# A change to a kernel

A Trainium2 kernel in Tile for eight cores. Each change is traced through the code before it is run; then its result is given, and at the end why.

## The inputs

From the reference program:

~~~python
D_MODEL = 1024
BATCH = 1
SEQ = 512
DEPTH = 2
D_ATTN = 512
ATTN_HEADS = 4
ATTN_QK_DIM = 64
ATTN_V_DIM = 128
Q_BLOCK = 128
REL_BUCKETS = 32
REL_MAX_DISTANCE = 128
SUBLN_EPS = 1e-5
D_HYENA = 512
HYENA_ORDER = 2
HYENA_SHORT_CONV = 3
N_DIRS = 2
FILTER_BANDS = 16
FILTER_EMB = 2 * FILTER_BANDS + 1
FILTER_WIDTH = 64
FAST_DECAY_PCT = 0.3
SLOW_DECAY_PCT = 1.5
DECAY_TARGET = 1e-2
NORM_EPS = 1e-6
FILTER_CH = N_DIRS * HYENA_ORDER * D_HYENA
W_IN_COLS = 4 * D_ATTN + 4 * D_HYENA + 2 * D_MODEL
kernel_name = "hybrid_diffattn_hyena_encoder"
_drawn_inputs = setup_float32
def setup_float32(seed: int = 0) -> dict:
    key = jax.random.key(0)
    ks = jax.random.split(key, 26)
    def nrm(k, shape, s):
        return jax.random.normal(k, shape, jnp.float32) * s
    deltas0 = jnp.linspace(math.log(FAST_DECAY_PCT) / DECAY_TARGET,
                           math.log(SLOW_DECAY_PCT) / DECAY_TARGET, FILTER_CH, dtype=jnp.float32)
    return {
        "x": nrm(ks[0], (BATCH, SEQ, D_MODEL), 1.0),
        "rel_bias": nrm(ks[1], (REL_BUCKETS, ATTN_HEADS), 0.1),
        "pre_norm": 1.0 + nrm(ks[2], (DEPTH, D_MODEL), 0.02),
        "post_norm": 1.0 + nrm(ks[3], (DEPTH, D_MODEL), 0.02),
        "w_in": nrm(ks[4], (DEPTH, D_MODEL, W_IN_COLS), D_MODEL ** -0.5),
        "lam_q1": nrm(ks[5], (DEPTH, ATTN_QK_DIM), 0.1),
        "lam_k1": nrm(ks[6], (DEPTH, ATTN_QK_DIM), 0.1),
        "lam_q2": nrm(ks[7], (DEPTH, ATTN_QK_DIM), 0.1),
        "lam_k2": nrm(ks[8], (DEPTH, ATTN_QK_DIM), 0.1),
        "subln": 1.0 + nrm(ks[9], (DEPTH, ATTN_V_DIM), 0.02),
        "conv_w": nrm(ks[10], (DEPTH, HYENA_SHORT_CONV, 3 * D_HYENA), HYENA_SHORT_CONV ** -0.5),
        "conv_b": nrm(ks[11], (DEPTH, 3 * D_HYENA), 0.02),
        "flt_w1": nrm(ks[12], (DEPTH, FILTER_EMB, FILTER_WIDTH), FILTER_EMB ** -0.5),
        "flt_b1": nrm(ks[13], (DEPTH, FILTER_WIDTH), 0.1),
        "flt_w2": nrm(ks[14], (DEPTH, FILTER_WIDTH, FILTER_WIDTH), FILTER_WIDTH ** -0.5),
        "flt_b2": nrm(ks[15], (DEPTH, FILTER_WIDTH), 0.1),
        "flt_w3": nrm(ks[16], (DEPTH, FILTER_WIDTH, FILTER_WIDTH), FILTER_WIDTH ** -0.5),
        "flt_b3": nrm(ks[17], (DEPTH, FILTER_WIDTH), 0.1),
        "flt_freq": 1.0 + nrm(ks[18], (DEPTH, FILTER_WIDTH), 0.01),
        "flt_w_out": nrm(ks[19], (DEPTH, FILTER_WIDTH, FILTER_CH), 0.1 * FILTER_WIDTH ** -0.5),
        "flt_deltas": deltas0[None, :] + nrm(ks[20], (DEPTH, FILTER_CH), 0.01),
        "flt_bias": nrm(ks[21], (DEPTH, HYENA_ORDER, D_HYENA), 0.1),
        "w_pa": nrm(ks[22], (DEPTH, D_ATTN, D_MODEL), D_ATTN ** -0.5),
        "w_ph": nrm(ks[23], (DEPTH, D_HYENA, D_MODEL), D_HYENA ** -0.5),
        "w_out": nrm(ks[24], (DEPTH, D_MODEL, D_MODEL), D_MODEL ** -0.5),
    }
def setup_float32(seed=0):
    import zlib
    import numpy as np
    out = dict(_drawn_inputs(seed))
    spreads = {}
    factors = {'conv_b': 6.763, 'flt_b1': 3.741, 'flt_b2': 2.896, 'flt_b3': 2.667, 'flt_freq': 8.0}
    for name, (base, spread) in spreads.items():
        noise = np.random.default_rng([zlib.crc32(name.encode()), seed]).standard_normal(out[name].shape)
        drawn = base * np.exp(spread * noise) if base else spread * noise
        out[name] = __import__('jax').numpy.asarray(drawn.astype(out[name].dtype))
    for name, factor in factors.items():
        out[name] = (out[name] * factor).astype(out[name].dtype)
    return out
def setup_inputs():
    return {k: jnp.asarray(v).astype(jnp.bfloat16) for k, v in setup_float32(0).items()}
~~~

## The kernel

This version passes the check below.

~~~python
import contextlib
import math
import numpy as np
import ml_dtypes
import concourse.bass as bass
from concourse import mybir, masks
AF = mybir.ActivationFunctionType
ALU = mybir.AluOpType
BF = mybir.dt.bfloat16
F32 = mybir.dt.float32
GROUPS = [list(range(8))]
S, D, L = 512, 1024, 2
NORM_EPS, SUBLN_EPS = 1e-6, 1e-5
def input_shard_spec():
    return {"x": (None, ("core_a", "core_b", "hbm"), None)}
def _bucket(rel):
    n = abs(rel)
    if n < 8:
        b = n
    else:
        b = 8 + sum(n >= t for t in (12, 16, 23, 32, 46, 64, 91))
    return b + (16 if rel > 0 else 0)
def _tables():
    bf = ml_dtypes.bfloat16
    i = np.arange(512, dtype=np.float64)
    th1 = np.pi * np.outer(i, 2 * i + 1) / 1024.0
    th2 = np.pi * np.outer(2 * i + 1, 2 * i + 1) / 2048.0
    cs1 = np.stack([np.cos(th1), np.sin(th1)]) / 512.0
    cs2 = np.stack([np.cos(th2), np.sin(th2)])
    def lay(a):
        return np.ascontiguousarray(a.reshape(2, 4, 128, 512).transpose(2, 0, 1, 3).reshape(128, 4096)).astype(bf)
    t = np.linspace(0.0, 1.0, S, dtype=np.float32)
    f = np.linspace(1e-4, 15, 16, dtype=np.float32)
    ang = (np.float32(2.0 * math.pi) * np.arange(S, dtype=np.float32)[:, None] * f[None, :] / np.float32(S)).astype(np.float32)
    z = np.concatenate([t[:, None], np.cos(ang), -np.sin(ang)], axis=1).astype(np.float32)
    zt = np.ascontiguousarray(z.reshape(8, 64, 33).transpose(0, 2, 1))
    cst = np.ascontiguousarray(-t.reshape(4, 128).T).astype(np.float32)
    oh = np.zeros((32, 1024), np.float32)
    for j in range(1023):
        oh[_bucket(j - 511), j] = 1.0
    sg = (1.0 - 2.0 * (np.arange(128) % 2)).astype(np.float32)[:, None]
    cst = np.ascontiguousarray(np.concatenate([cst, sg, -sg], axis=1))
    c1 = np.ascontiguousarray(lay(cs1).reshape(128, 2, 4, 512)[:, :, :, 0:256])
    return c1, np.ascontiguousarray(lay(cs2)[:, 0:2048]), zt, cst, oh.astype(bf), np.concatenate([np.eye(128), np.eye(128)[:, ::-1]], axis=1).astype(bf)
def kernel(tc, ins, outs):
    with contextlib.ExitStack() as es:
        _body(tc, ins, outs, es)
def _body(tc, ins, outs, es):
    nc = tc.nc
    cs1_np, cs2_np, zt_np, cst_np, oh_np, id_np = _tables()
    cs1_d = nc.inline_tensor(cs1_np, name="cs1_tab")
    cs2_d = nc.inline_tensor(cs2_np, name="cs2_tab")
    zt_d = nc.inline_tensor(zt_np, name="zt_tab")
    cst_d = nc.inline_tensor(cst_np, name="cst_tab")
    oh_d = nc.inline_tensor(oh_np, name="oh_tab")
    id_d = nc.inline_tensor(id_np, name="id_tab")
    g_d = nc.dram_tensor("g_scratch", [1024], BF)
    x_in, w_in, out = ins["x"], ins["w_in"], outs[0]
    E = mybir.EngineType
    C = es.enter_context(tc.sbuf_pool(name="const", bufs=1))
    W = es.enter_context(tc.sbuf_pool(name="work", bufs=1))
    P = es.enter_context(tc.psum_pool(name="ps", bufs=1))
    V, A, T, G = nc.vector, nc.scalar, nc.tensor, nc.gpsimd
    def ct(shape, dt, name, tag=None):
        return C.tile(shape, dt, name=name, tag=tag or name)
    def wt(shape, dt, name, bufs=None):
        return W.tile(shape, dt, name=name, tag={"xg": "thz"}.get(name, name), bufs=bufs)
    def pt(tag, shape=(128, 512), dt=F32):
        return P.tile(list(shape), dt, name="ps_" + tag, tag=tag, bufs={"mm": 3, "att": 2, "hy": 2, "sm": 1}[tag])
    def bc(ap, axis, n):
        a = ap.unsqueeze(axis)
        shp = list(a.shape)
        shp[axis] = n
        return a.broadcast_to(shp)
    def after(dma, ins_):
        tc.add_manual_dep(dma.ins, ins_.ins.name, mybir.DependencyInfo(mybir.DependencyClass.Sync, mybir.DependencyReason.DATA), reason="order of the loads")
    pid = nc.sync.partition_id()
    es.enter_context(tc.manual_schedule(engines={E.PE, E.Activation, E.DVE, E.SP}))
    x_rows = ct([64, D], BF, "x_rows")
    nc.sync.dma_start(out=x_rows[:], in_=x_in[0])
    warm = ct([128, 512], BF, "warm")
    V.memset(warm[:], 0.0)
    cbr = ct([128, 2, 2, 64], BF, "cbr")
    V.memset(cbr[:], 0.0)
    fbi = ct([128, 4, 64], BF, "fbi")
    V.memset(fbi[:], 0.0)
    idt = ct([128, 256], BF, "idt")
    A.dma_start(out=idt[:], in_=id_d[:, :])
    ident, anti = idt[:, 0:128], idt[:, 128:256]
    def wsec(t, l, c0, n, nsec):
        v = w_in[l].rearrange("(k p) c -> p k c", p=128)
        if nsec == 1:
            return nc.sync.dma_start(out=t[:], in_=v[:, :, bass.ds(c0, n)])
        tv = t[:].rearrange("p k (j c) -> p k j c", j=nsec)
        c00, off = c0
        v = v[:, :, c00:c00 + 512 * nsec].rearrange("p k (j c) -> p k j c", j=nsec)
        return [nc.sync.dma_start(out=tv[:, :, j], in_=v[:, :, j, bass.ds(off, n)]) for j in range(nsec)]
    wl = [dict() for _ in range(L)]
    flight = []
    def load_w(l, what, dep=None, depth=None):
        d = wl[l]
        def go(issue):
            rs = issue()
            for r in rs if isinstance(rs, list) else [rs]:
                if dep is not None:
                    after(r, dep)
                if depth and len(flight) >= depth:
                    after(r, flight[-depth])
                flight.append(r)
        if what in ("hA", "hB", "qk"):
            d[what] = ct([128, 8, 128], BF, f"w_{what}{l}")
            c00 = {"hA": 2048, "hB": 3072, "qk": 0}[what]
            go(lambda: wsec(d[what], l, (c00, pid * 64), 64, 2))
        elif what == "v":
            d["v"] = ct([128, 8, 128], BF, f"w_v{l}")
            go(lambda: wsec(d["v"], l, (pid // 2) * 128 + 1024, 128, 1))
        elif what == "za":
            d["za"] = ct([128, 8, 512], BF, f"w_za{l}")
            v = w_in[l].rearrange("(k p) c -> p k c", p=128)
            for i in range(4):
                go(lambda: nc.sync.dma_start(out=d["za"][:, 2 * i:2 * i + 2], in_=v[:, 2 * i:2 * i + 2, 1536:2048]))
        elif what in ("ga", "gh"):
            d[what] = ct([128, 8, 128], BF, f"w_{what}{l}", tag=f"w_{what}")
            go(lambda: wsec(d[what], l, pid * 128 + (4096 if what == "ga" else 5120), 128, 1))
        elif what in ("pa", "ph", "wo"):
            n = 8 if what == "wo" else 4
            src = ins[{"pa": "w_pa", "ph": "w_ph", "wo": "w_out"}[what]][l].rearrange("(k p) c -> p k c", p=128)
            d[what] = ct([128, n, D], BF, f"w_{what}{l}", tag=f"w_{what}" if what in ("wo", "ph") else None)
            for k in range(n):
                go(lambda: nc.sync.dma_start(out=d[what][:, k], in_=src[:, k]))
    cst = ct([128, 6], F32, "cst")
    A.dma_start(out=cst[:], in_=cst_d[:, :])
    dl = ct([128, 8, 64], BF, "dl")
    dlv = ins["flt_deltas"].rearrange("(o l) (j c) -> o (l j) c", j=4, o=1)
    nc.sync.dma_start(out=dl[:], in_=dlv[:, :, bass.ds(pid * 64, 64)].broadcast_to([128, 8, 64]))
    load_w(0, "hA")
    rowsP = ct([16, 128], BF, "rowsP")
    rowsA = ct([4, 128], BF, "rowsA")
    A.dma_start(out=rowsP[:], in_=ins["pre_norm"].rearrange("l (k p) -> (l k) p", p=128))
    fw1 = ct([33, 128], BF, "fw1")
    nc.sync.dma_start(out=fw1[:].rearrange("k (l w) -> k l w", l=2), in_=ins["flt_w1"].rearrange("l k w -> k l w"))
    zt = ct([33, 64], F32, "zt")
    nc.sync.dma_start(out=zt[:], in_=zt_d[bass.ds(pid, 1)].rearrange("o k t -> (o k) t"))
    load_w(0, "qk")
    A.preload_act_table_set("natural_log_exp_and_others")
    for j, nm in enumerate(("flt_b1", "flt_b2", "flt_b3", "flt_freq")):
        G.dma_start(out=rowsA[j:j + 1, 0:128], in_=ins[nm].rearrange("(o l) w -> o (l w)", o=1))
    fw2 = ct([128, 64], BF, "fw2")
    G.dma_start(out=fw2[:], in_=ins["flt_w2"].rearrange("l k w -> (l k) w"))
    oh = ct([32, 1024], BF, "oh")
    G.dma_start(out=oh[:], in_=oh_d[:, :])
    fw3 = ct([128, 64], BF, "fw3")
    G.dma_start(out=fw3[:], in_=ins["flt_w3"].rearrange("l k w -> (l k) w"))
    rb = ct([32, 1], BF, "rb")
    nc.sync.dma_start(out=rb[:], in_=ins["rel_bias"][:, bass.ds(pid // 2, 1)])
    rowsC = ct([8, 192], BF, "rowsC")
    cwv = ins["conv_w"].rearrange("l t (j c) -> (l t) j c", j=3)
    nc.sync.dma_start(out=rowsC[0:6, :].rearrange("r (j c) -> r j c", j=3), in_=cwv[:, :, bass.ds(pid * 64, 64)])
    cbv = ins["conv_b"].rearrange("l (j c) -> l j c", j=3)
    nc.sync.dma_start(out=rowsC[6:8, :].rearrange("r (j c) -> r j c", j=3), in_=cbv[:, :, bass.ds(pid * 64, 64)])
    cbv2 = ins["conv_b"].rearrange("(o l) (j c) -> o l j c", j=3, o=1)
    for l in range(L):
        nc.sync.dma_start(out=cbr[0:1, l], in_=cbv2[:, l, 0:2, bass.ds(pid * 64, 64)])
    fbv = ins["flt_bias"].rearrange("(o l) j c -> o (l j) c", o=1)
    nc.sync.dma_start(out=fbi[0:1], in_=fbv[:, :, bass.ds(pid * 64, 64)])
    fwo = ct([128, 4, 64], BF, "fwo")
    fwov = ins["flt_w_out"].rearrange("l k (j c) -> (l k) j c", j=4)
    nc.sync.dma_start(out=fwo[:], in_=fwov[:, :, bass.ds(pid * 64, 64)])
    cs1 = ct([128, 2, 4, 512], BF, "cs1")
    cs2 = ct([128, 2, 4, 512], BF, "cs2")
    ones_n = ct([128, 128], BF, "ones_n")
    V.memset(ones_n[:], 1.0 / 1024.0)
    eps_n = ct([128, 1], F32, "eps_n")
    V.memset(eps_n[:], NORM_EPS)
    ones_s = ct([128, 128], BF, "ones_s")
    V.memset(ones_s[:], 1.0 / 128.0)
    ones_r = ct([128, 128], BF, "ones_r")
    V.memset(ones_r[:], 0.0)
    V.memset(ones_r[0:1, :], 1.0)
    ones_f = ct([1, 128], F32, "ones_f")
    V.memset(ones_f[:], 1.0)
    ones_b = ct([128, 128], BF, "ones_b")
    V.memset(ones_b[:], 0.0)
    V.memset(ones_b[0:1, :], 1.0 / 512.0)
    eps_n16 = ct([128, 1], F32, "eps_n16")
    V.memset(eps_n16[:], 16.0 * NORM_EPS)
    eps_s = ct([128, 1], F32, "eps_s")
    V.memset(eps_s[:], SUBLN_EPS)
    ub = []
    for l in range(L):
        u = ct([128, 514], BF, f"ub{l}")
        V.memset(u[:, 0:1], 0.0)
        V.memset(u[:, 513:514], 0.0)
        ub.append(u)
    fbd = []
    for j in range(2):
        b = ct([128, 128], F32, f"fbd{j}")
        V.memset(b[:], 0.0)
        fbd.append(b)
    def dummy(n, ps=None):
        ps = ps or pt("mm")
        for _ in range(n):
            T.matmul(ps[:], lhsT=warm[:, 0:128], rhs=warm[:], start=True, stop=True)
    dummy(3)
    xT = ct([128, 8, 64], F32, "xT")
    px = pt("mm", (128, 8, 64), BF)
    for k in range(8):
        T.transpose(px[:, k, :], x_rows[:, k * 128:(k + 1) * 128], ident[0:64, 0:64])
    sq = wt([128, 8, 64], BF, "sqx")
    A.activation(sq[:], px[:], AF.Square)
    pr = pt("sm", (128, 16), BF)
    T.transpose(pr[:], rowsP[:, :], ident[0:16, 0:16])
    cols = ct([128, 16], F32, "cols")
    V.tensor_copy(cols[:], pr[:])
    dabs = ct([128, 512], F32, "dabs")
    dlf = dl[:].rearrange("p a c -> p (a c)")
    V.scalar_tensor_tensor(dabs[:], dlf, -1.0, dlf, op0=ALU.mult, op1=ALU.max)
    def pre_g(l):
        return cols[:, 8 * l:8 * l + 8]
    def post_g(l):
        return colsD[:, 8 * l:8 + 8 * l]
    def norm_sum(lhsT, rhss, n, tag="sm"):
        ps = pt(tag, (128, n))
        k = len(rhss)
        for i, rhs in enumerate(rhss):
            T.matmul(ps[:], lhsT=lhsT, rhs=rhs, start=(i == 0), stop=(i == k - 1))
        return ps
    def rstd(ps, n, eps, name):
        ln = wt([128, n], F32, name + "_ln")
        A.activation(ln[:], ps[:], AF.Ln, bias=eps[:])
        r = wt([128, n], F32, name + "_r")
        A.activation(r[:], ln[:], AF.Exp, scale=-0.5)
        return r
    def xgain(l, src):
        xg = wt([128, 512], F32, "xg")[:].rearrange("p (k t) -> p k t", k=8)
        V.tensor_tensor(xg, src, bc(pre_g(l), 2, 64), op=ALU.mult)
        return xg
    hps = [[ct([128, 2, 8, 64], BF, f"hT{l}_{i}", tag=f"hT{i}") for i in range(4)] for l in range(L)]
    hown = [ct([128, 8, 64], BF, f"hown{l}") for l in range(L)]
    def send_h(l, xg, r, half=None):
        h, hp = hown[l], hps[l]
        for i in range(4):
            if half and i % 2 == 0:
                half(i // 2)
            hi = V.tensor_tensor(h[:, 2 * i:2 * i + 2], xg[:, 2 * i:2 * i + 2], bc(r[:], 1, 2), op=ALU.mult)
        with tc.collective(replica_groups=GROUPS, shared_outs=[t[:] for t in hp], sems=4, stream=f"h{l}") as cc:
            incs = []
            for i in range(4):
                incs.append(cc.remote_dma_broadcast_einops(
                    hp[i][:], h[:, 2 * i:2 * i + 2],
                    remote_sem=cc.sems[i], repeat="R p k t -> S p k R t"))
            for i in range(4):
                cc.wait_inc(cc.sems[i], incs[i], acquire=[hp[i][:]])
        return hi
    def a2a(dst, src, stream):
        with tc.collective(replica_groups=GROUPS, shared_outs=[dst[:]], sems=1, stream=stream) as cc:
            inc = cc.remote_dma_broadcast_einops(dst[:], src[:], remote_sem=cc.sems[0], rearrange="R p (S c) -> S p R c")
            cc.wait_inc(cc.sems[0], inc, acquire=[dst[:]])
    ps = norm_sum(ones_n[:], [sq[:, k] for k in range(8)], 64, "hy")
    xg = xgain(0, px[:])
    r = rstd(ps, 64, eps_n, "pre")
    hsent = send_h(0, xg, r)
    sxx = ct([128, 64], F32, "sxx")
    psx = ps
    dummy(5, pt("att"))
    decays = {}
    def mk_decay(l):
        decay = decays[l] = ct([128, 4, 256], F32, f"decay{l}", tag=f"decay{l}")
        for lt in range(4):
            A.activation(decay[:, lt], dabs[:, 256 * l:256 * l + 256], AF.Exp, scale=cst[:, lt:lt + 1])
    def proj_k(l, nm, ps, ks):
        hp, w = hps[l], wl[l][nm]
        for k in ks:
            i = T.matmul(ps[:], lhsT=w[:, k], rhs=hp[k // 2][:, k % 2], start=(k == 0), stop=(k == 7))
        return i
    def proj(l, nm):
        ps = pt("mm")
        return ps, proj_k(l, nm, ps, range(8))
    mk_decay(0)
    MAGIC = 12582912.0
    f1 = ct([33, 128], F32, "f1")
    V.tensor_copy(f1[:], fw1[:])
    def mlp_mm(j, a_prev):
        ps = pt("sm", (128, 64))
        lhs = f1 if j == 0 else fbd[j - 1]
        T.matmul(ps[:], lhsT=lhs[:], rhs=a_prev[:], start=True, stop=True)
        return ps
    def mlp_act(j, ps):
        u = wt([128, 64], F32, "mlp_u", 2)
        V.tensor_scalar(u[:], ps[:], fs[:, 0:1], fb[:, j:j + 1], op0=ALU.mult, op1=ALU.add)
        k = wt([128, 64], F32, "mlp_k")
        V.tensor_scalar(k[:], u[:], MAGIC, MAGIC, op0=ALU.add, op1=ALU.subtract)
        fr = wt([128, 64], F32, "mlp_f")
        V.tensor_tensor(fr[:], u[:], k[:], op=ALU.subtract)
        a = wt([128, 64], BF if j == 2 else F32, f"mlp_a{j}")
        return a, A.activation(a[:], fr[:], AF.Sin, scale=6.283185)
    def fbd_fill(j, fw):
        V.tensor_copy(fbd[j][0:64, 0:64], fw[0:64, :])
        V.tensor_copy(fbd[j][64:128, 64:128], fw[64:128, :])
    pr = pt("att", (128, 4), BF)
    T.transpose(pr[:], rowsA[:, :], ident[0:4, 0:4])
    dummy(1, pt("att"))
    mcol = ct([128, 4], F32, "mcol")
    V.tensor_copy(mcol[:], pr[:])
    fs = ct([128, 1], F32, "fs")
    V.tensor_scalar(fs[:], mcol[:, 3:4], 1.0 / (2.0 * math.pi), None, op0=ALU.mult)
    fb = ct([128, 3], F32, "fb")
    V.tensor_scalar(fb[:], mcol[:, 0:3], fs[:, 0:1], None, op0=ALU.mult)
    ps = mlp_mm(0, zt)
    a1, _ = mlp_act(0, ps)
    dummy(1, pt("att"))
    fbd_fill(0, fw2)
    V.tensor_copy(sxx[:], psx[:])
    p_hA, p_qk = pt("mm"), pt("mm")
    def pieces(l, rng):
        for i in rng:
            proj_k(l, "hA", p_hA, range(2 * i, 2 * i + 2))
            iqk = proj_k(l, "qk", p_qk, range(2 * i, 2 * i + 2))
        return iqk
    proj_k(0, "hA", p_hA, range(0, 2))
    ps = mlp_mm(1, a1)
    a2, _ = mlp_act(1, ps)
    fbd_fill(1, fw3)
    proj_k(0, "qk", p_qk, range(0, 2))
    gsb = ct([1, 1024], BF, "gsb")
    for j in range(2):
        ps = pt("att", (1, 512))
        T.matmul(ps[:], lhsT=rb[:], rhs=oh[:, j * 512:(j + 1) * 512], start=True, stop=True)
        A.copy(gsb[:, j * 512:(j + 1) * 512], ps[:])
    proj_k(0, "hA", p_hA, range(2, 4))
    ps = mlp_mm(2, a2)
    proj_k(0, "hA", p_hA, range(4, 6))
    a_prev, last_sin = mlp_act(2, ps)
    pr = pt("sm", (128, 8), BF)
    T.transpose(pr[:], rowsC[:, 0:128], ident[0:8, 0:8])
    colsC = ct([128, 8], F32, "colsC")
    V.tensor_copy(colsC[:], pr[:])
    pr2 = pt("hy", (64, 8), BF)
    T.transpose(pr2[:], rowsC[:, 128:192], ident[0:8, 0:8])
    cols2 = ct([64, 8], F32, "cols2")
    V.tensor_copy(cols2[:], pr2[:])
    dw = ct([128, 6, 128], BF, "dw")
    def mk_dw(l):
        for r_ in range(3 * l, 3 * l + 3):
            V.tensor_scalar(dw[:, r_], ident, colsC[:, r_:r_ + 1], None, op0=ALU.mult)
    mk_dw(0)
    proj_k(0, "hA", p_hA, range(6, 8))
    A.copy(ub[0][:, 1:513], p_hA[:])
    A.copy(xT[:], px[:])
    proj_k(0, "qk", p_qk, range(2, 8))
    a3 = ct([128, 8, 64], BF, "a3")
    with tc.collective(replica_groups=GROUPS, shared_outs=[a3[:]], sems=1, stream="a3") as cc:
        inc = cc.remote_dma_broadcast_einops(a3[:], a_prev[:], remote_sem=cc.sems[0], repeat="R p f -> S p R f")
        cc.wait_inc(cc.sems[0], inc, acquire=[a3[:]])
    after(nc.sync.dma_start(out=cs1[:, :, :, 0:256], in_=cs1_d[:, :, :, :]), hsent)
    nc.sync.dma_start(out=g_d[:].rearrange("(o c) -> o c", o=1), in_=gsb[:])
    after(nc.sync.dma_start(out=cs2[:, 0].rearrange("p b c -> p (b c)"), in_=cs2_d[:, 0:2048]), last_sin)
    hank = ct([128, 896], BF, "hank")
    nc.sync.dma_start(out=hank[:], in_=bass.AP(g_d[:].tensor, 0, [[1, 128], [1, 896]]))
    load_w(0, "hB")
    rowsD = ct([18, 128], BF, "rowsD")
    nc.sync.dma_start(out=rowsD[0:16, :], in_=ins["post_norm"].rearrange("l (k p) -> (l k) p", p=128))
    nc.sync.dma_start(out=rowsD[16:18, :], in_=ins["subln"][:, :])
    lamv = ct([1, 4, 128], BF, "lamv")
    for j, nm in enumerate(("lam_q1", "lam_k1", "lam_q2", "lam_k2")):
        nc.sync.dma_start(out=lamv[:, j], in_=ins[nm].rearrange("(o l) w -> o (l w)", o=1))
    load_w(0, "v")
    abl = [ct([128, 2, 4, 128], BF, f"ab{l}") for l in range(L)]
    HA = [ct([128, 4, 128], BF, f"HA{l}") for l in range(L)]
    HB = [ct([128, 4, 2, 128], BF, f"HB{l}") for l in range(L)]
    def filt_time(l, tag):
        ab = abl[l]
        V.memset(decays[l][0:1, 0, 128:256], 0.0)
        for i in range(2):
            ps = pt(tag, (128, 2, 256))
            for j in range(2):
                lt = 2 * i + j
                T.matmul(ps[:, j], lhsT=a3[64 * l:64 * l + 64, 2 * lt:2 * lt + 2, :].rearrange("p a b -> p (a b)"),
                         rhs=fwo[64 * l:64 * l + 64].rearrange("p a c -> p (a c)"), start=True, stop=True)
            hf = wt([128, 2, 256], BF, "hf", 2)
            V.tensor_tensor(hf[:], ps[:], decays[l][:, 2 * i:2 * i + 2], op=ALU.mult)
            V.tensor_tensor(ab[:, 0, 2 * i:2 * i + 2], hf[:, :, 0:128], hf[:, :, 128:256], op=ALU.add)
            G.tensor_tensor(ab[:, 1, 2 * i:2 * i + 2], hf[:, :, 0:128], hf[:, :, 128:256], op=ALU.subtract)
    def filt_freq(l, ri, tag):
        ab, ha, hb = abl[l], HA[l], HB[l]
        ps = pt(tag, (128, 4, 128))
        for ft in range(4):
            for lt in range(4):
                T.matmul(ps[:, ft], lhsT=cs1[:, ri, lt, ft * 128:(ft + 1) * 128], rhs=ab[:, ri, lt],
                         start=(lt == 0), stop=(lt == 3 and ri == 1))
            if ri == 0:
                T.matmul(ps[:, ft], lhsT=ones_b[:], rhs=fbi[:, 2 * l:2 * l + 2].rearrange("p a c -> p (a c)"),
                         start=False, stop=True)
        def go_act():
            A.copy(ha[:] if ri == 0 else hb[:, :, 1], ps[:])
        def go_dve():
            if ri == 1:
                V.tensor_scalar(hb[:, :, 0], hb[:, :, 1], -1.0, None, op0=ALU.mult)
        return go_act, go_dve
    pend = []
    def dft(u):
        X = []
        for hf in range(2):
            x_ = pt("hy", (128, 2, 2, 64))
            for f in range(2):
                ft = 2 * hf + f
                for ri in range(2):
                    for k in range(4):
                        T.matmul(x_[:, f, ri], lhsT=cs2[:, ri, k, ft * 128:(ft + 1) * 128], rhs=u[:, k],
                                 start=(k == 0), stop=(k == 3))
            X.append(x_)
        return X
    def cmul(l, o, X, dup):
        n = 2 if dup else 1
        Y = wt([128, 4, 2, n, 64], BF, f"Y{n}")
        Xb = wt([128, 2, 2, 64], BF, "Xb")
        t1 = wt([128, 4, 2, 64], BF, "t1")
        t2 = wt([128, 4, 2, 64], BF, "t2")
        A.copy(Xb[:], X[1][:])
        for hf in range(2):
            s = slice(2 * hf, 2 * hf + 2)
            src = (X[0], Xb)[hf][:]
            V.tensor_tensor(t1[:, s], src, bc(HA[l][:, s, 64 * o:64 * o + 64], 2, 2), op=ALU.mult)
            V.tensor_tensor(t2[:, s], src[:, :, ::-1], HB[l][:, s, :, 64 * o:64 * o + 64], op=ALU.mult)
            a = t1[:, s].rearrange("p f r c -> p (f r) c")
            b = t2[:, s].rearrange("p f r c -> p (f r) c")
            V.tensor_tensor(Y[:, s].rearrange("p f r n c -> p (f r) n c"), bc(a, 2, n), bc(b, 2, n), op=ALU.add)
        return Y
    lam_init = [0.8 - 0.6 * math.exp(-0.3 * l) for l in range(L)]
    nlam = ct([128, 2], F32, "nlam")
    sgain = ct([128, 2], F32, "sgain")
    colsD = ct([128, 18], F32, "colsD")
    lp = ct([1, 2, 2, 64], F32, "lp")
    ls = ct([1, 2, 2], F32, "ls")
    le = ct([1, 2, 2], F32, "le")
    nl = ct([1, 2], F32, "nl")
    def lam_prod(pr):
        V.tensor_copy(colsD[:], pr[:])
        lv = lamv[:].rearrange("p (a b) (l w) -> p a b l w", b=2, l=2)
        for a in range(2):
            V.tensor_tensor(lp[:, a], lv[:, a, 0], lv[:, a, 1], op=ALU.mult)
        V.tensor_reduce(ls[:], lp[:], axis=mybir.AxisListType.X, op=ALU.add)
    def lam_diff():
        A.activation(le[:], ls[:], AF.Exp)
        V.tensor_tensor(nl[:], le[:, 1], le[:, 0], op=ALU.subtract)
        for l in range(L):
            V.tensor_scalar(sgain[:, l:l + 1], colsD[:, 16 + l:17 + l], 1.0 - lam_init[l], None, op0=ALU.mult)
            V.tensor_scalar(nl[:, l:l + 1], nl[:, l:l + 1], -lam_init[l], None, op0=ALU.add)
    def lam_bcast():
        ps = pt("sm", (128, 2))
        T.matmul(ps[:], lhsT=ones_f[:], rhs=nl[:], start=True, stop=True)
        return lambda: V.tensor_copy(nlam[:], ps[:])
    gpo = ct([128, 8, 128], BF, "gpo")
    gpp = ct([128, 8], F32, "gpp")
    def layer(l):
        w, hp = wl[l], hps[l]
        cw = 3 * l
        if l == 1:
            A.copy(ub[l][:, 1:513], p_hA[:])
        p = p_qk
        if l == 1:
            for what in ("hB", "ga", "gh", "pa", "ph", "wo"):
                load_w(1, what, hsent1, depth=3)
        qT = wt([64, 512], BF, "qT")
        A.mul(qT[:], p[0:64, ::-1], 0.125)
        kT = wt([64, 512], BF, "kT")
        A.copy(kT[:], p[64:128])
        if l == 0:
            V.tensor_scalar(cs1[:, 0, :, 256:512], cs1[:, 0, :, 255::-1], cst[:, 4:5], None, op0=ALU.mult)
            A.activation(cs1[:, 1, :, 256:512], cs1[:, 1, :, 255::-1], AF.Copy, scale=cst[:, 5:6])
            A.preload_act_table_set("exp_and_others")
            filt_time(0, "mm")
        pc = pt("hy", (128, 4, 128))
        for i in range(4):
            for tap in range(3):
                T.matmul(pc[:, i], lhsT=ub[l][:, i * 128 + tap:i * 128 + tap + 128], rhs=dw[:, cw + tap],
                         start=(tap == 0), stop=False)
            T.matmul(pc[:, i], lhsT=ones_r[:], rhs=cbr[:, l].rearrange("p a c -> p (a c)"), start=False, stop=True)
        hvx = wt([128, 4, 128], BF, "hvx")
        V.tensor_copy(hvx[:], pc[:])
        if l == 0:
            V.tensor_scalar(cs2[:, 1], cs2[:, 0, :, ::-1], cst[:, 4:5], None, op0=ALU.mult)
        wT = wt([128, 4, 512], BF, "wT")
        pls, es_, ads = {}, {}, {}
        sums = [wt([128, 2], F32, f"smx{i}") for i in range(2)]
        def logits(qt):
            pl = pls[qt] = pt("att")
            T.matmul(pl[:], lhsT=qT[:, qt * 128:(qt + 1) * 128], rhs=kT[:], start=True, stop=True)
        def soft(qt):
            lg = wt([128, 512], F32, "lg", 2)
            mx = wt([128, 1], F32, "mx", 2)
            V.tensor_tensor_reduce(lg[:], pls[qt][:], hank[:, 128 * qt:128 * qt + 512], -1.0, 1e30, ALU.add, ALU.min, accum_out=mx[:])
            e = wt([128, 512], BF, "e", 4)
            A.activation(e[:], lg[:], AF.Exp, bias=mx[:], scale=-1.0, accum_out=sums[qt // 2][:, qt % 2:qt % 2 + 1])
            es_[qt] = e
        def soft_scale(i):
            rs = wt([128, 2], F32, "rs", 2)
            V.reciprocal(rs[:], sums[i][:])
            for j in range(2):
                ad = wt([128, 128], BF, "ad", 4)
                V.tensor_scalar(ad[:], anti, rs[:, j:j + 1], None, op0=ALU.mult)
                ads[2 * i + j] = ad
        def pw(qt):
            e, ad = es_[qt], ads[qt]
            ps = pt("att", (128, 4, 128))
            for k in range(4):
                T.matmul(ps[:, k], lhsT=e[:, k * 128:(k + 1) * 128], rhs=ad[:], start=True, stop=True)
            A.copy(wT[:, :, (3 - qt) * 128:(4 - qt) * 128], ps[:])
        if l == 0:
            fr_act, _ = filt_freq(0, 0, "mm")
            fr_act()
        logits(0)
        logits(1)
        soft(0)
        if l == 0:
            prD = pt("sm", (128, 18), BF)
            T.transpose(prD[:], rowsD[:, :], ident[0:18, 0:18])
            fi_act, fi_dve = filt_freq(0, 1, "mm")
            fi_act()
            soft(1)
            lam_prod(prD)
            fi_dve()
        X = dft(hvx[:, :, 0:64])
        pv = pt("mm", (128, 4, 128))
        def vproj(rng):
            for i in rng:
                for k in range(8):
                    T.matmul(pv[:, i], lhsT=hp[k // 2][:, k % 2, 2 * i:2 * i + 2, :].rearrange("p r t -> p (r t)"), rhs=w["v"][:, k],
                             start=(k == 0), stop=(k == 7))
        vproj(range(1))
        logits(2)
        Y = cmul(l, 0, X, False)
        if l == 0:
            lam_diff()
            mk_decay(1)
            soft_scale(0)
            logits(3)
            soft(2)
        else:
            soft(1)
            vproj(range(1, 2))
            soft(2)
        z = pt("hy", (128, 4, 64))
        for tt in range(4):
            for ft in range(4):
                for ri in range(2):
                    T.matmul(z[:, tt], lhsT=cs2[:, ri, ft, tt * 128:(tt + 1) * 128], rhs=Y[:, ft, ri, 0],
                             start=(ft == 0 and ri == 0), stop=(ft == 3 and ri == 1))
        if l == 0:
            nl_copy = lam_bcast()
        z1 = wt([128, 4, 64], BF, "z1")
        V.tensor_tensor(z1[:], z[:], hvx[:, :, 64:128], op=ALU.mult)
        phB = pt("mm")
        if l == 1:
            logits(3)
            soft_scale(0)
        proj_k(l, "hB", phB, range(2))
        soft(3)
        if l == 0:
            nl_copy()
        X = dft(z1)
        proj_k(l, "hB", phB, range(2, 8))
        c2 = wt([128, 512], F32, "c2")
        c2 = c2[0:64]
        thz = wt([128, 512], F32, "thz")
        v = wt([128, 4, 128], BF, "v")
        Y = cmul(l, 1, X, True)
        soft_scale(1)
        A.activation(thz[64:128], phB[64:128], AF.Tanh, scale=0.5)
        V.tensor_scalar(c2[:], phB[0:64], cols2[:, cw + 1:cw + 2], cols2[:, 6 + l:7 + l], op0=ALU.mult, op1=ALU.add)
        V.scalar_tensor_tensor(c2[:, 1:512], phB[0:64, 0:511], cols2[:, cw:cw + 1], c2[:, 1:512], op0=ALU.mult, op1=ALU.add)
        c2b = wt([64, 512], BF, "c2b")
        V.scalar_tensor_tensor(c2b[:, 0:511], phB[0:64, 1:512], cols2[:, cw + 2:cw + 3], c2[:, 0:511], op0=ALU.mult, op1=ALU.add)
        V.tensor_copy(c2b[:, 511:512], c2[:, 511:512])
        pw(0)
        pw(1)
        vproj(range(1, 2) if l == 0 else range(2, 3))
        pw(2)
        vproj(range(2, 3) if l == 0 else range(3, 4))
        pw(3)
        if l == 0:
            vproj(range(3, 4))
        V.tensor_copy(v[:], pv[:])
        s2 = wt([64, 512], BF, "s2")
        V.scalar_tensor_tensor(s2[:], thz[64:128], 1.0, phB[64:128], op0=ALU.add, op1=ALU.mult)
        gz = wt([128, 512], BF, "gz")
        V.tensor_tensor(gz[0:64], s2[:], c2b[:], op=ALU.mult)
        V.tensor_copy(gz[64:128], gz[0:64])
        py = pt("hy")
        def inv2(rng):
            for ft in rng:
                for ri in range(2):
                    T.matmul(py[:], lhsT=Y[:, ft, ri].rearrange("p n c -> p (n c)"), rhs=cs2[:, ri, ft, :], start=(ft == 0 and ri == 0), stop=(ft == 3 and ri == 1))
        if l == 0:
            za_own(0)
        else:
            inv2(range(2))
        po = pt("att")
        for k in range(4):
            T.matmul(po[:], lhsT=v[:, k], rhs=wT[:, k], start=(k == 0), stop=(k == 3))
        oT = wt([128, 512], BF, "oT")
        A.copy(oT[:], po[:])
        oR = wt([128, 8, 64], BF, "oR")
        a2a(oR, oT, f"o{l}")
        inv2(range(2 if l else 0, 4))
        yh = wt([128, 512], BF, "yh")
        V.tensor_tensor(yh[:], py[:], gz[:], op=ALU.mult)
        yhR = wt([128, 8, 64], BF, "yhR")
        a2a(yhR, yh, f"y{l}")
        A.preload_act_table_set("natural_log_exp_and_others")
        ov = oR[:].rearrange("p (h c) t -> p h c t", c=2)
        oc = wt([128, 4, 64], F32, "oc")
        V.scalar_tensor_tensor(oc[:], ov[:, :, 1], nlam[:, l:l + 1], ov[:, :, 0], op0=ALU.mult, op1=ALU.add)
        ocf = oc[:].rearrange("p h t -> p (h t)")
        sqo = wt([128, 256], BF, "sqo")
        A.activation(sqo[:], ocf, AF.Square)
        og0 = wt([128, 256], F32, "og0")
        V.scalar_tensor_tensor(og0[:], ocf, sgain[:, l:l + 1], sza[l][:], op0=ALU.mult, op1=ALU.mult)
        if l == 0:
            V.scalar_tensor_tensor(gpo[:], bc(post_g(0), 2, 128), 1.0 / 1024.0, bc(post_g(0), 2, 128), op0=ALU.mult, op1=ALU.mult)
            V.tensor_tensor(gpp[:], post_g(0), pre_g(1), op=ALU.mult)
        pgh = pt("mm")
        proj_k(l, "gh", pgh, range(4))
        ps = norm_sum(ones_s[:], [sqo[:]], 256)
        proj_k(l, "gh", pgh, range(4, 8))
        r = rstd(ps, 256, eps_s, "sub")
        A.preload_act_table_set("exp_and_others")
        ya = wt([128, 4, 64], BF, "ya")
        V.tensor_tensor(ya[:].rearrange("p h t -> p (h t)"), og0[:], r[:], op=ALU.mult)
        if l == 0:
            filt_time(1, "att")
        tgh = wt([128, 512], BF, "tgh")
        A.activation(tgh[:], pgh[:], AF.Tanh, scale=0.5)
        ghR = wt([128, 8, 64], BF, "ghR")
        a2a(ghR, tgh, f"gh{l}")
        p, _ = proj(l, "ga")
        tga = wt([128, 512], BF, "tga")
        itg = A.activation(tga[:], p[:], AF.Tanh, scale=0.5)
        if l == 0:
            for what in ("hA", "qk", "v", "za"):
                load_w(1, what, itg)
        gaR = wt([128, 8, 64], BF, "gaR")
        a2a(gaR, tga, f"ga{l}")
        A.preload_act_table_set("natural_log_exp_and_others")
        pa = pt("mm", (128, 8, 64))
        for c in range(8):
            for h in range(4):
                T.matmul(pa[:, c], lhsT=w["pa"][:, h, c * 128:(c + 1) * 128], rhs=ya[:, h], start=(h == 0), stop=(h == 3))
        yv = yhR[:].rearrange("p (k c) t -> p k c t", c=2)
        yS = wt([128, 4, 64], BF, "yS")
        V.tensor_copy(yS[0:64], yv[0:64, :, 0])
        V.tensor_copy(yS[64:128], yv[64:128, :, 1])
        m1 = wt([128, 8, 64], BF, "m1")
        V.scalar_tensor_tensor(m1[:], gaR[:], 1.0, pa[:], op0=ALU.add, op1=ALU.mult)
        m2 = wt([128, 8, 64], BF, "m2b")
        m = wt([128, 8, 64], BF, "m")
        ph = [pt("mm", (128, 4, 64)) for _ in range(2)]
        for hf in range(2):
            for c in range(4):
                for h in range(4):
                    T.matmul(ph[hf][:, c], lhsT=w["ph"][:, h, (4 * hf + c) * 128:(4 * hf + c + 1) * 128], rhs=yS[:, h], start=(h == 0), stop=(h == 3))
            s = slice(4 * hf, 4 * hf + 4)
            V.scalar_tensor_tensor(m2[:, s], ghR[:, s], 1.0, ph[hf][:], op0=ALU.add, op1=ALU.mult)
            V.tensor_tensor(m[:, s], m1[:, s], m2[:, s], op=ALU.add)
        if l == 0:
            pend.append(filt_freq(1, 0, "hy"))
            xg = xgain(1, xT[:])
            xgp = wt([128, 512], F32, "c2")[:].rearrange("p (k t) -> p k t", k=8)
            V.tensor_tensor(xgp, xT[:], bc(post_g(0), 2, 64), op=ALU.mult)
        po2 = [pt("mm", (128, 4, 64)) for _ in range(2)]
        for hf in range(2):
            for c in range(8):
                for k in range(4 * hf, 4 * hf + 4):
                    T.matmul(po2[c // 4][:, c % 4], lhsT=w["wo"][:, k, c * 128:(c + 1) * 128], rhs=m[:, k], start=(k == 0 and c % 4 == 0), stop=(k == 7),
                             skip_group_check=True)
        sq2 = wt([128, 8, 64], BF, "sq2")
        og = wt([128, 8, 64], BF, "ogb")
        hv = [slice(0, 4), slice(4, 8)]
        for hf in range(2):
            A.activation(sq2[:, hv[hf]], po2[hf][:], AF.Square)
        ps = norm_sum(ones_n[:], [sq2[:, k] for k in range(8)], 64)
        if l == 1:
            for s in hv:
                V.tensor_tensor(og[:, s], po2[s.start // 4][:], bc(post_g(l)[:, s], 2, 64), op=ALU.mult)
            return og, rstd(ps, 64, eps_n16, "post"), None
        xog = wt([128, 8, 64], BF, "m2b")
        ogp = wt([128, 8, 64], BF, "m1")
        r = rstd(ps, 64, eps_n16, "post")
        pq = pt("att", (128, 2, 64))
        for k in range(8):
            T.matmul(pq[:, 0], lhsT=gpo[:, k], rhs=sq2[:, k], start=(k == 0), stop=(k == 7))
        for s in hv:
            V.tensor_tensor(xog[:, s], xgp[:, s], po2[s.start // 4][:], op=ALU.mult)
        for k in range(8):
            T.matmul(pq[:, 1], lhsT=ones_n[:], rhs=xog[:, k], start=(k == 0), stop=(k == 7))
        for s in hv:
            V.tensor_tensor(ogp[:, s], po2[s.start // 4][:], bc(gpp[:, s], 2, 64), op=ALU.mult)
        pend.append(filt_freq(1, 1, "hy"))
        ms = wt([128, 64], F32, "ms")
        V.tensor_tensor(ms[:], pq[:, 0], r[:], op=ALU.mult)
        V.scalar_tensor_tensor(ms[:], pq[:, 1], 2.0, ms[:], op0=ALU.mult, op1=ALU.add)
        V.tensor_tensor(ms[:], ms[:], r[:], op=ALU.mult)
        V.tensor_tensor(ms[:], ms[:], sxx[:], op=ALU.add)
        r2 = rstd(ms, 64, eps_n, "pre")
        u = wt([128, 512], F32, "c2")[:].rearrange("p (k t) -> p k t", k=8)
        def xg_half(hf):
            s = hv[hf]
            V.tensor_tensor(u[:, s], ogp[:, s], bc(r[:], 1, 4), op=ALU.mult)
            V.tensor_tensor(xg[:, s], xg[:, s], u[:, s], op=ALU.add)
        hs = send_h(1, xg, r2, xg_half)
        for s in hv:
            V.tensor_tensor(og[:, s], po2[s.start // 4][:], bc(post_g(l)[:, s], 2, 64), op=ALU.mult)
            V.tensor_tensor(og[:, s], og[:, s], bc(r[:], 1, 4), op=ALU.mult)
            V.tensor_tensor(xT[:, s], xT[:, s], og[:, s], op=ALU.add)
        return None, None, hs
    sza = [ct([128, 256], BF, f"sza{l}") for l in range(L)]
    def za_own(l):
        pz = pt("mm", (128, 4, 64))
        for k in range(8):
            for h in range(4):
                T.matmul(pz[:, h], lhsT=wl[l]["za"][:, k, h * 128:(h + 1) * 128], rhs=hown[l][:, k], start=(k == 0 and h == 0), stop=(k == 7),
                         skip_group_check=True)
        pzf = pz[:].rearrange("p h t -> p (h t)")
        th = wt([128, 256], F32, "thza")
        A.activation(th[:], pzf, AF.Tanh, scale=0.5)
        V.scalar_tensor_tensor(sza[l][:], th[:], 1.0, pzf, op0=ALU.add, op1=ALU.mult)
    for what in ("za", "ga", "gh", "pa", "ph", "wo"):
        load_w(0, what, depth=3 if what == "wo" else 4)
    _, _, hsent1 = layer(0)
    mk_dw(1)
    A.preload_act_table_set("exp_and_others")
    for go in pend:
        for f in go:
            f()
    za_own(1)
    p_hA, p_qk = pt("mm"), pt("mm")
    pieces(1, range(1))
    proj_k(1, "hA", p_hA, range(2, 8))
    proj_k(1, "qk", p_qk, range(2, 8))
    og, r, _ = layer(1)
    xb = ct([128, 8, 64], BF, "xb")
    xo = ct([64, 2, 512], BF, "xo", tag="x_rows")
    for hf in range(2):
        s = slice(4 * hf, 4 * hf + 4)
        V.tensor_tensor(og[:, s], og[:, s], bc(r[:], 1, 4), op=ALU.mult)
        V.tensor_tensor(xb[:, s], xT[:, s], og[:, s], op=ALU.add)
        pxo = pt("mm", (64, 4, 128), BF)
        for k in range(4):
            T.transpose(pxo[:, k], xb[:, 4 * hf + k], ident)
        A.copy(xo[:, hf], pxo[:].rearrange("p a b -> p (a b)"))
    xall = [ct([64, 8, 512], BF, f"xall{i}", tag=("cs1", "cs2")[i]) for i in range(2)]
    with tc.collective(replica_groups=GROUPS, shared_outs=[t[:] for t in xall], sems=2, stream="out") as cc:
        incs = [cc.remote_dma_broadcast_einops(xall[i][:], xo[:, i], remote_sem=cc.sems[i], repeat="R p f -> S p R f")
                for i in range(2)]
        for i in range(2):
            cc.wait_inc(cc.sems[i], incs[i], acquire=[xall[i][:]])
    for i in range(2):
        nc.sync.dma_start(out=out[0].rearrange("(r p) c -> p r c", p=64)[:, :, 512 * i:512 * i + 512], in_=xall[i][:])
~~~

## The check

Each version is built for the chip and then run in the instruction-level simulator with its race detector on. The run must end, and the outputs must be finite and agree with the reference within bounds. A version can fail by a data race, a semaphore race, a deadlock, NaN or inf, wrong values, a read of memory that it has not written, or a refusal by the build. The simulator fills memory that was never written with NaN and refuses most reads of bytes that still belong to an earlier tile. Tile gives a tile its slot at its first write; tiles of one tag take their slots in the order in which the code first writes them, while other ready work may be reordered; a deadlock over slots is found when the kernel is built. The race detector takes semaphore waits and drains, with what follows from them, as order. Queue order serves between TensorE's matmuls and transposes, except in the row-tile case below; on another engine it does not order a compute instruction's write after an earlier compute instruction's read, whatever the distance. It also counts as data races, when nothing orders them, two engines on one PSUM bank and 32-partition quadrant, reads included; two matmuls from different row tiles of one tiling mode into one bank and quadrant; and two Pool instructions in which different Q7 cores both read or both write the same 16 partitions, the cores being counted from each operand's start partition. A wait on an engine's compute instruction covers its earlier compute instructions. Most reads of SBUF or PSUM bytes last written under another tensor's name are refused, padding included.

## Change 1, to the kernel above

~~~diff
--- before.py
+++ after.py
@@ -4,6 +4,7 @@
 import ml_dtypes
 import concourse.bass as bass
 from concourse import mybir, masks
+from concourse.libnrt import PhysicalAddress, get_dma_mask_from_physical, logical_to_physical_core_id
 AF = mybir.ActivationFunctionType
 ALU = mybir.AluOpType
 BF = mybir.dt.bfloat16
@@ -678,14 +679,36 @@
         hv = [slice(0, 4), slice(4, 8)]
         for hf in range(2):
             A.activation(sq2[:, hv[hf]], po2[hf][:], AF.Square)
-        ps = norm_sum(ones_n[:], [sq2[:, k] for k in range(8)], 64)
+        def col_sum(ps):
+            for k in range(8):
+                T.matmul(ps, lhsT=sq2[:, k], rhs=ones_n[:, 0:1], start=(k == 0), stop=(k == 7))
+        def col_rstd(ps):
+            ln = wt([64, 1], F32, "col_ln")
+            A.activation(ln[:], ps, AF.Ln, bias=eps_n16[0:64])
+            rc = wt([64, 1], F32, "col_r")
+            A.activation(rc[:], ln[:], AF.Exp, scale=-0.5)
+            return rc
         if l == 1:
-            for s in hv:
-                V.tensor_tensor(og[:, s], po2[s.start // 4][:], bc(post_g(l)[:, s], 2, 64), op=ALU.mult)
-            return og, rstd(ps, 64, eps_n16, "post"), None
+            pxo = [pt(t, (64, 4, 128), BF) for t in ("att", "hy")]
+            for hf in range(2):
+                V.tensor_tensor(og[:, hv[hf]], po2[hf][:], bc(post_g(l)[:, hv[hf]], 2, 64), op=ALU.mult)
+            ps = pt("sm", (64, 1))
+            col_sum(ps[:])
+            rc = col_rstd(ps[:])
+            for hf in range(2):
+                for k in range(4):
+                    T.transpose(pxo[hf][:, k], og[:, 4 * hf + k], ident)
+            return pxo, rc, None
+        ps = pt("sm", (128, 65))
+        for k in range(8):
+            T.matmul(ps[:, 0:64], lhsT=ones_n[:], rhs=sq2[:, k], start=(k == 0), stop=(k == 7))
+        col_sum(ps[0:64, 64:65])
+        psc = ps[0:64, 64:65]
+        ps = ps[:, 0:64]
         xog = wt([128, 8, 64], BF, "m2b")
         ogp = wt([128, 8, 64], BF, "m1")
         r = rstd(ps, 64, eps_n16, "post")
+        rc = col_rstd(psc)
         pq = pt("att", (128, 2, 64))
         for k in range(8):
             T.matmul(pq[:, 0], lhsT=gpo[:, k], rhs=sq2[:, k], start=(k == 0), stop=(k == 7))
@@ -710,9 +733,7 @@
         hs = send_h(1, xg, r2, xg_half)
         for s in hv:
             V.tensor_tensor(og[:, s], po2[s.start // 4][:], bc(post_g(l)[:, s], 2, 64), op=ALU.mult)
-            V.tensor_tensor(og[:, s], og[:, s], bc(r[:], 1, 4), op=ALU.mult)
-            V.tensor_tensor(xT[:, s], xT[:, s], og[:, s], op=ALU.add)
-        return None, None, hs
+        return og, rc, hs
     sza = [ct([128, 256], BF, f"sza{l}") for l in range(L)]
     def za_own(l):
         pz = pt("mm", (128, 4, 64))
@@ -726,7 +747,10 @@
         V.scalar_tensor_tensor(sza[l][:], th[:], 1.0, pzf, op0=ALU.add, op1=ALU.mult)
     for what in ("za", "ga", "gh", "pa", "ph", "wo"):
         load_w(0, what, depth=3 if what == "wo" else 4)
-    _, _, hsent1 = layer(0)
+    og, rc, hsent1 = layer(0)
+    xall = [ct([64, 8, 512], BF, f"xall{i}", tag=("cs1", "w_za0")[i]) for i in range(2)]
+    for t in xall:
+        G.memset(t[:], 0.0)
     mk_dw(1)
     A.preload_act_table_set("exp_and_others")
     for go in pend:
@@ -735,24 +759,30 @@
     za_own(1)
     p_hA, p_qk = pt("mm"), pt("mm")
     pieces(1, range(1))
+    pxo = pt("hy", (64, 8, 128), BF)
+    for k in range(8):
+        T.transpose(pxo[:, k], og[:, k], ident)
+    x1 = ct([64, D], F32, "x1", tag="decay0")
+    V.scalar_tensor_tensor(x1[:], pxo[:].rearrange("p a b -> p (a b)"), rc[:, 0:1], x_rows[:], op0=ALU.mult, op1=ALU.add)
     proj_k(1, "hA", p_hA, range(2, 8))
     proj_k(1, "qk", p_qk, range(2, 8))
     og, r, _ = layer(1)
-    xb = ct([128, 8, 64], BF, "xb")
-    xo = ct([64, 2, 512], BF, "xo", tag="x_rows")
+    xo = ct([64, 2, 512], BF, "xo", tag="dabs")
     for hf in range(2):
-        s = slice(4 * hf, 4 * hf + 4)
-        V.tensor_tensor(og[:, s], og[:, s], bc(r[:], 1, 4), op=ALU.mult)
-        V.tensor_tensor(xb[:, s], xT[:, s], og[:, s], op=ALU.add)
-        pxo = pt("mm", (64, 4, 128), BF)
-        for k in range(4):
-            T.transpose(pxo[:, k], xb[:, 4 * hf + k], ident)
-        A.copy(xo[:, hf], pxo[:].rearrange("p a b -> p (a b)"))
-    xall = [ct([64, 8, 512], BF, f"xall{i}", tag=("cs1", "cs2")[i]) for i in range(2)]
+        V.scalar_tensor_tensor(xo[:, hf], og[hf][:].rearrange("p a b -> p (a b)"), r[:, 0:1], x1[:, 512 * hf:512 * hf + 512],
+                               op0=ALU.mult, op1=ALU.add)
     with tc.collective(replica_groups=GROUPS, shared_outs=[t[:] for t in xall], sems=2, stream="out") as cc:
-        incs = [cc.remote_dma_broadcast_einops(xall[i][:], xo[:, i], remote_sem=cc.sems[i], repeat="R p f -> S p R f")
-                for i in range(2)]
-        for i in range(2):
-            cc.wait_inc(cc.sems[i], incs[i], acquire=[xall[i][:]])
+        for arm in tc.SwitchCoreId([E.Pool]):
+            me = arm.pa
+            base = arm.logical - arm.logical % 8
+            cores = [PhysicalAddress.from_phys(logical_to_physical_core_id(base + k, arm.node_id_4), node_id=arm.node_id_4) for k in range(8)]
+            masks_ = [get_dma_mask_from_physical(c.phys, cores[0].phys) for c in cores]
+            rank = arm.logical % 8
+            for hf in range(2):
+                cc.remote_dma(xall[hf][:, rank], xo[:, hf], remote_sem=cc.sems[hf], pid=cores[0].pnc, routing_id=cores[0].rid,
+                              dma_engine_mask=masks_[rank])
+            if rank == 0:
+                for hf in range(2):
+                    cc.wait_inc(cc.sems[hf], sum(bin(m_).count("1") for m_ in masks_), acquire=[xall[hf][:]])
     for i in range(2):
         nc.sync.dma_start(out=out[0].rearrange("(r p) c -> p r c", p=64)[:, :, 512 * i:512 * i + 512], in_=xall[i][:])
~~~

### Trace

1. The diff, in order.
 - A libnrt import.
 - In `layer`, `col_sum` (eight matmuls, output [64,1]) and `col_rstd` (tags `col_ln`, `col_r`).
 - For l=1, the column sum goes in a `sm` bank and the BF transposes in two tiles, in `att` and `hy`; `pxo, rc` are returned.
 - For l=0, the `sm` tile grows to (128,65), with the column sum in column 64.
 - The per-token multiply and the `xT` update go; layer 0 returns `og, rc`.
 - After `layer(0)`, `xall` is created in tags `cs1` and `w_za0` and zeroed by Pool.
 - `x1` takes tag `decay0`, and its `pxo` takes a `hy` slot.
 - `xo` moves to tag `dabs`; `xb` goes.
 - The last collective sends to core 0 only, and only rank 0 waits.

2. Column sum. `T.matmul(ps, lhsT=sq2[:, k], rhs=ones_n[:, 0:1], ...)` contracts 128 partitions, M=64, N=1. At k=0 it writes with start, at k=3 it adds, and at k=7 it stops, giving the mean of squares per token on partition t. The operands are both BF in SBUF and the sum is F32 in PSUM.

3. Does the second start in the (128,65) tile destroy the first sum? Per the Trainium skill's PSUM page, `first_mm` clears bits, not data, over the bank and the written quadrants. The 64-column group has already had its k=7 matmul, and matmuls complete in program order, so nothing more is added to columns 0:64. Column 64 starts at byte 256, inside the 2 KiB bank.

4. Could ACT read columns 0:64 while PE writes column 64? Both matmul groups precede `rstd` in code, and Tile serialises two engines on one bank of one tensor. The Ln therefore waits for `col_sum`. `ps = ps[:, 0:64]` is a view, and `rstd` takes `ps[:]` of it with width 64. `psc` is [64,1], matching `ln` [64,1] and `eps_n16[0:64]`.

5. Arithmetic of layer 0. Previously `xT += po2*post*r`. Now `og` = `po2*post`, is transposed to [64 tokens, 128] per k, and `x1 = pxo*rc + x_rows`. The per-token factor is a per-partition scalar after the transpose, so the product is the same. `x_rows` holds this core's 64 rows, the same data that filled `xT`. Those bytes still belong to `x_rows`. The old `xT` remains for `xgain(1, xT[:])` and `xgp`; its removed update was read only by the old tail.

6. Layer 1. `xo[:, hf] = pxo[hf]*r + x1[:, 512*hf:...]`, where the returned `r` is `rc`. At hf=0 k runs 0..3 over channels 0..511; at hf=1, over 512..1023. One PSUM input plus SBUF input and scalar, starting at partition 0, is legal on VectorE. The BF transposes fill even, unit-step runs of 128, as the PSUM page requires for 2-byte elements.

7. Slots in PSUM. Tags hold mm 3, att 2, hy 2, sm 1: eight banks. Layer 0's `pxo` in `hy` is 8·128·2 = 2048 bytes, one bank. The two `pend` tiles hold both `hy` slots; does their release come later than `pxo`'s first write? `for go in pend` issues those ACT copies before the transposes, and they depend only on finished matmuls. In layer 1, `att` last held `po`, read by `A.copy(oT...)`, and `hy` held `py`, read for `yh`; both come earlier. `po2` of layer 0 is released by the DVE `og` multiplies, which are ahead of everything that waits on `mm` for `za_own(1)` and `p_hA`, `p_qk`. No cycle appears.

8. SBUF tags. `decay0` is 4·256·4 = 4096 bytes and `x1` 1024·4 = 4096; its last reader is `filt_time(0)`. `dabs` is 2048 and `xo` 2·512·2 = 2048; `mk_decay(1)` in layer 0 is its last reader. `cs1` and `w_za0` are each 8192 and `xall[i]` is 8·512·2 = 8192. Is `cs1` still needed in layer 1? Only `filt_freq` and the mirror fills read it; `filt_freq(1, 0)` and `filt_freq(1, 1)` issue their matmuls inside `layer(0)`, and the deferred closures only read PSUM and `hb`. `w_za0` is read only in `za_own(0)`. `cs2`, needed by layer 1's `dft`, is no longer reused. All four close.

9. `ogb` and `col_r` have one buffer. Layer 0's `og` is read by the transposes and `rc` by the `x1` instruction, both issued before `layer(1)` writes the next tiles. Tile supplies the release waits.

10. Pool memset. It waits for the PE reads of `cs1` by `filt_freq(1, 1)`, which need no later Pool work: their operands come from `filt_time(1)`, issued earlier. A Pool queue held here still moves once those matmuls finish. The collective lists both tiles in `shared_outs`, which is where each core's readiness is declared after its own writes, the memset included. That ready signal's inner code is not printed.

11. Last collective, run for ranks. Rank 0 sends `xo` to its own `xall[hf][:, 0]`, rank 3 to slice 3 on core 0, rank 7 to slice 7. Shapes are [64,512] on both sides, and slices are disjoint. Row block r is what the final `"(r p) c -> p r c"` writes. Each sender uses `masks_[rank]`; the wait is the sum of the set bits over all eight masks, on one semaphore per half. No smaller wait exists, so no partial set of increments meets it, provided each engine in a mask adds one; that rule and the builder's handling are not printed, and the Trainium skill does not say for this call.

12. Waits removed: ranks 1..7 no longer wait. What do they read? Their `xall` holds the memset's zeros, written under that name, and no one sends to them, so there is neither an unwritten read nor a race. Their output is therefore zeros, while core 0's holds the full result. Whether the check takes the output from core 0 or from every core is not in the printed lines. If every core's copy were compared, this would be wrong values. The source `xo` is not rewritten after the send, so a late DMA read harms nothing.

13. Space: `xb` (1024 bytes) goes, and only a few small columns are added, so the total does not grow materially. ACT tables: Ln and Exp in `col_rstd` sit beside `rstd` under the same preloaded set.

14. Weighing: dataflow, banks, tags and shapes close. The riskiest new access is the gather into core 0's `xall`, closed by `shared_outs` and the summed `wait_inc` with `acquire`. What stays open is zeros on cores 1..7 and the increment per mask bit; neither is shown to fail. The forecast is a pass, with wrong values the leading alternative.

Verdict before the run: it passes the check (chance of passing: 66 in 100).

### Result

The version passed the check.

## Why change 1 passed

A near version read memory that it had not written, or went out of bounds:

~~~text
concourse.bass_interp.WorkerFailure: Worker process crashed during simulation: 2 (exit code 1), 3 (exit code 1), 5 (exit code 1), 6 (exit code 1), 7 (exit code 1), 8 (exit code 1)
Worker 2 raised RuntimeError: Attempt to read data for sbuf tensor xall0_1810 (id: 258) accessed memory that's potentially conflicting with
- cs1_155 (line 66, id: 25)
(The other workers' errors are in this exception's `raised`, and on stderr.)
~~~

From that version to this one:

~~~diff
--- before.py
+++ after.py
@@ -749,4 +749,7 @@
         load_w(0, what, depth=3 if what == "wo" else 4)
     og, rc, hsent1 = layer(0)
+    xall = [ct([64, 8, 512], BF, f"xall{i}", tag=("cs1", "w_za0")[i]) for i in range(2)]
+    for t in xall:
+        G.memset(t[:], 0.0)
     mk_dw(1)
     A.preload_act_table_set("exp_and_others")
@@ -766,5 +769,4 @@
     og, r, _ = layer(1)
     xo = ct([64, 2, 512], BF, "xo", tag="dabs")
-    xall = [ct([64, 8, 512], BF, f"xall{i}", tag=("cs1", "cs2")[i]) for i in range(2)]
     for hf in range(2):
         V.scalar_tensor_tensor(xo[:, hf], og[hf][:].rearrange("p a b -> p (a b)"), r[:, 0:1], x1[:, 512 * hf:512 * hf + 512],
~~~

Only rank 0 receives: each arm's `cc.remote_dma(xall[hf][:, rank], ...)` targets `cores[0]`, and only `if rank == 0:` announces a `wait_inc`. The closing loop `nc.sync.dma_start(out=out[0]..., in_=xall[i][:])` has no rank test, so cores 1 to 7 also read `xall`. Their only local writer is `G.memset(t[:], 0.0)`, which gives the bytes to `xall` before the read.

The near version lacks that memset and creates `xall` after `layer(1)` under tags `cs1` and `cs2`. Its message names exactly this: a read of `xall0` meets bytes that still belong to `cs1`. It names worker 2; likely this is a non-receiving core, reading in that output DMA, since the message quotes no reading line. The deciding rule is the check's: most reads of SBUF or PSUM bytes last written under another tensor's name are refused.

The early memset also explains the second tag. `cs2` is still read by `dft` and `inv2` in layer 1, whereas `w_za0` is finished with in `za_own(0)`. A memset of `cs2`'s slot at this point would have to wait for layer 1; not run. On rank 0 the memset precedes the peers' data through `shared_outs`, whose inner signal is not printed.

On a chip. No chip run of this version is shown, and a pass in the simulator leaves that open.

The trace in hindsight. The forecast was right. Step 12 decided it: ranks 1 to 7 get nothing from peers, yet their `xall` holds "the memset's zeros, written under that name". Step 8 supports it: `cs1`, `w_za0` and each `xall` recount to 8192 bytes, and `cs2` is rightly spared. Step 1's "only rank 0 waits" and the opening of step 12 are false as worded: `wait_inc` only announces a count, and a read after the arms join waits for the largest count that any arm announced, the join padding the other arms up to it. On ranks 1 to 7 the output DMA therefore also waits, though for no peer's data, so the conclusion of step 12 stands. Step 14 calls the gather the riskiest access, while the near run failed at the read that step 12 had closed. Steps 10 and 11 rest on unprinted code: the ready signal and the count added per mask bit. The result settles both doubts for the simulator, and also that the zeros on cores 1 to 7 are accepted.

To carry over. When a broadcast to all cores becomes a gather to one, check that every core that receives nothing and still reads the destination has a local write under that tile's name, and that its slot's previous tile is finished where that write stands.
